# A change to a kernel

A Trainium2 kernel in raw Bass. Each change is traced through the code before it is run; then its result is given, and at the end why.

## The inputs

From the reference program:

~~~python
D_MODEL = 1024
BATCH = 1
SEQ = 512
DEPTH = 2
HEAD_DIM = 128
RET_HEADS = D_MODEL // (2 * HEAD_DIM)
RET_DK = HEAD_DIM
RET_DV = HEAD_DIM
HGRN_HEADS = D_MODEL // (2 * HEAD_DIM)
HGRN_DK = HEAD_DIM
HGRN_DV = HEAD_DIM
RET_WIDTH = RET_HEADS * RET_DV
HGRN_WIDTH = HGRN_HEADS * HGRN_DV
MIX_WIDTH = RET_WIDTH + HGRN_WIDTH
RET_QK_W = RET_HEADS * RET_DK
HGRN_QK_W = HGRN_HEADS * HGRN_DK
SPLIT_SIZES = (RET_QK_W, RET_QK_W, RET_WIDTH, RET_WIDTH,
               HGRN_QK_W, HGRN_QK_W, HGRN_WIDTH, HGRN_WIDTH)
IN_COLS = sum(SPLIT_SIZES)
D_FF = 2816
CONV_WIDTH = 3
CHUNK = 64
ROPE_BASE = 10000.0
EPS = 1e-6
N_MOD = 6
PLE_DIM = 256
HEAD_DIM_2 = 64
N_Q_HEADS = 16
N_KV_HEADS = 4
Q_PER_KV = N_Q_HEADS // N_KV_HEADS
WINDOW = 128
BLOCK = 128
ROPE_THETA = 10000.0
ATT_Q = N_Q_HEADS * HEAD_DIM_2
ATT_KV = N_KV_HEADS * HEAD_DIM_2
RW_HEADS = 16
RW_HEAD = 64
RW_DIM = RW_HEADS * RW_HEAD
DECAY_RANK = 64
ICLR_RANK = 64
GATE_RANK = 160
FFN_DIM = 2816
CONV_W = 3
def setup_inputs(seed=0):
    out = dict(first_inputs(seed))
    for name, value in second_inputs(seed + 1).items():
        if name != "x":
            out[name + "_2"] = value
    return out
def setup_inputs(seed=0):
    import zlib
    import numpy as np
    out = dict(_drawn_inputs(seed))
    spreads = {}
    factors = {'ret_norm_w': 6.259,
     'hgrn_norm_w': 5.295,
     'hgrn_lb_logits': 8.0,
     'norm2_w': 2.92,
     'conv_b': 8.0,
     'att_sinks_2': 4.739,
     'rw_gn_b_2': 4.947,
     'conv_b_2': 4.929}
    for name, (base, spread) in spreads.items():
        noise = np.random.default_rng([zlib.crc32(name.encode()), seed]).standard_normal(out[name].shape)
        drawn = base * np.exp(spread * noise) if base else spread * noise
        out[name] = __import__('jax').numpy.asarray(drawn.astype(out[name].dtype))
    for name, factor in factors.items():
        out[name] = (out[name] * factor).astype(out[name].dtype)
    return out
~~~

## The kernel

This version passes the check below. Parts that the changes do not touch are left out, as marked.

~~~python
from contextlib import ExitStack
import numpy as np
import concourse.bass as bass
from concourse import mybir
F32 = mybir.dt.float32
F32R = mybir.dt.float32r
I32 = mybir.dt.int32
ALU = mybir.AluOpType
ACT = mybir.ActivationFunctionType
AX = mybir.AxisListType
P = 128
D = 1024
S = 512
KD = D // P
DEPTH = 2
EPS = 1e-6
# ... lines 17 to 23 stand in the diff
        self.free = [sem(f"{name}_free{r}") for r in range(readers)]
        self.depth = depth
        self.claimed = self.made = 0
        self.got = [0] * readers
# ... lines 28 to 37 left out
    def get(self, eng, r=0):
# ... lines 39 to 44 left out
class Steps:
    def __init__(self, eng, own):
        self.eng, self.own, self.count, self.last = eng, own, 0, None
    def do(self, ins, signal=None):
        if signal is None:
            self.count += 1
            signal = (self.own, self.count)
        ins.then_inc(signal[0], 1)
        self.last = signal
        return signal
    def settle(self):
        if self.last is not None:
            self.eng.wait_ge(*self.last)
class Scope:
    def __init__(self, nc, ctx, tag):
        self.nc, self.ctx, self.tag, self.sems = nc, ctx, tag, []
    def sb(self, name, shape, dt=F32):
        return self.ctx.enter_context(self.nc.sbuf_tensor(f"{self.tag}_{name}", shape, dt))
    def ps(self, name, shape):
        return self.ctx.enter_context(self.nc.psum_tensor(f"{self.tag}_{name}", shape, F32))
    def sem(self, name):
        s = self.ctx.enter_context(self.nc.semaphore(f"{self.tag}_{name}"))
        self.sems.append(s)
        return s
    def flow(self, name, depth, readers=1):
        return Flow(self.sem, name, depth, readers)
    def clear(self):
        nc = self.nc
        engines = (nc.gpsimd, nc.vector, nc.scalar, nc.tensor, nc.sync)
        for i, s in enumerate(self.sems):
# ... lines 75 to 115 stand in the diff
        for k in range(ks):
# ... lines 117 to 119 left out
            pe.matmul(out, self.hi[:, s, a], hh[:, k0 + k, :], start=first and k == 0, stop=False)
            pe.matmul(out, self.hi[:, s, a], hl[:, k0 + k, :], start=False, stop=False)
            mm = pe.matmul(out, self.lo[:, s, a], hh[:, k0 + k, :], start=False, stop=last and k == ks - 1)
            if k == ks - 1:
                mm.then_inc(self.used, 1)
            yield k
    def project(self, pe, out, hh, hl, k0=0, first=True, last=True, between=None, ready=None):
        for k in self.blocks(pe, out, hh, hl, k0, first, last, ready):
            if between is not None:
                between(k)
    def project_tokens(self, pe, outs, hh, hl, u, cols, ready=None):
# ... lines 131 to 141 left out
        mm.then_inc(self.used, 1)
class Norm:
    def __init__(self, sc, h_hi, h_lo, sq, xn, h, acc, rstd):
        self.sq, self.xn, self.h, self.acc, self.rstd = sq, xn, h, acc, rstd
        self.hh, self.hl = h_hi, h_lo
        self.f_sq = sc.flow("norm_sq", 2)
        self.f_sum = sc.flow("norm_sum", 1)
        self.f_acc = sc.flow("norm_acc", 1)
        self.f_rstd = sc.flow("norm_rstd", 1)
        self.f_xn = sc.flow("norm_xn", 2)
        self.f_h = sc.flow("norm_h", 2)
        self.f_hi = sc.flow("norm_hi", KD)
        self.f_lo = sc.flow("norm_lo", KD)
# ... lines 155 to 165 left out
    def act_affine(self, st, scale, shift):
        for k in range(KD):
# ... lines 168 to 170 left out
            st.do(st.eng.activation(self.h[:, b, :], self.xn[:, b, :], ACT.Identity,
                                    scale=scale[:, k:k + 1], bias=bias), self.f_h.put())
# ... lines 173 to 184 left out
    def dve_normalise(self, st, x):
        self.f_rstd.get(st.eng)
        for k in range(KD + 1):
# ... lines 188 to 192 left out
            if k >= 1:
# ... lines 194 to 201 stand in the diff
                                       ALU.subtract), (self.f_h.free[0], k + 1))
# ... lines 203 to 208 left out
class Ada:
    def __init__(self, sc, bank, c_act, ones, units, slots=2):
        self.SLOTS = slots
        self.units, self.bank, self.c_act, self.ones = units, bank, c_act, ones
        self.raw = sc.sb("ada_raw", [P, self.SLOTS, D])
        self.rows = sc.sb("ada_rows", [P, 2, P])
        self.loaded = [sc.sem(f"ada_loaded{i}") for i in range(self.SLOTS)]
        self.scaled, self.summed, self.used = sc.sem("ada_scaled"), sc.sem("ada_summed"), sc.sem("ada_used")
        self.at = 0
    def load(self, sp, n):
        if n >= self.SLOTS:
            sp.wait_ge(self.summed, n - self.SLOTS + 1)
        sp.dma_start(self.raw[:, n % self.SLOTS, :], self.units[n]).then_inc(self.loaded[n % self.SLOTS], 16)
    def scale(self, st, n):
        s = n % self.SLOTS
        st.eng.wait_ge(self.loaded[s], 16 * (n // self.SLOTS + 1))
        w = self.raw[:, s, :].rearrange("p (k m) -> p k m", k=KD)
        c = self.c_act[:, :].unsqueeze(2).broadcast_to([P, KD, P])
        st.do(st.eng.tensor_tensor(w, w, c, ALU.mult), (self.scaled, n + 1))
    def add(self, st, n):
        st.eng.wait_ge(self.scaled, n + 1)
        if n >= 2:
            st.eng.wait_ge(self.used, n - 1)
        w = self.raw[:, n % self.SLOTS, :].rearrange("p (k m) -> p m k", k=KD)
        st.do(st.eng.tensor_reduce(self.rows[:, n % 2, :], w, AX.X, ALU.add), (self.summed, n + 1))
    def product(self, pe):
# ... lines 235 to 238 left out
        mm.then_inc(self.used, 1)
A_COLS = {"norm1": 8, "norm2": 8, "ret_w": 4, "hgrn_w": 4, "lb0": 4, "lb1": 4, "lsel": 1, "ada_b": 32, "ada_b_next": 16,
          "conv0": KF, "conv1": KF, "conv2": KF, "conv_b": KF}
RW = 1024
# ... lines 243 to 245 left out
def offsets(cols):
    at, out = 0, {}
# ... lines 248 to 255 left out
def prologue(nc, io, keep):
    with ExitStack() as ctx:
        sc = Scope(nc, ctx, "pro")
        bank = sc.ps("bank", [P, 512])
        ada = Ada(sc, bank, keep["c_act"], keep["ones"], [io["ada_first"][n] for n in range(16)], slots=8)
# ... lines 261 to 264 left out
        with nc.Block() as block:
# ... lines 266 to 276 left out
            def _(act):
                act.wait_ge(in_, 64)
                act.activation(e[:, :], keep["c_raw"][:, :], ACT.Exp, scale=-1.0).then_inc(sig, 1)
            @block.vector
            def _(dve):
# ... lines 282 to 291 left out
                for n in range(16):
                    ada.add(st, n)
                dve.wait_ge(ada.used, 16)
                st.do(dve.tensor_tensor(keep["mod_pre"][:, :], bank[:, 0:16], par[:, :], ALU.add))
            @block.gpsimd
            def _(pool):
                st = Steps(pool, pool_own)
                pool.wait_ge(c_made, 1)
                for n in range(16):
                    ada.scale(st, n)
            @block.tensor
            def _(pe):
                for _ in range(16):
                    ada.product(pe)
# ... lines 306 to 312 stand in the diff
        hh, hl = sc.sb("h_hi", [P, KD, S], F32R), sc.sb("h_lo", [P, KD, S], F32R)
        mh, ml = sc.sb("m_hi", [P, KD, S], F32R), sc.sb("m_lo", [P, KD, S], F32R)
        units = [(io["a_wv"][l, g, u], D) for g in range(2) for u in range(4)]
# ... lines 316 to 322 stand in the diff
        masks = sc.sb("masks", [P, LEVELS, P], I32)
        reset = sc.sb("reset", [P, S])
        scale1 = sc.sb("scale1", [P, KD])
        raw, sw = sc.sb("raw", [P, 2, S]), sc.sb("sw", [P, 2, S])
# ... lines 327 to 347 left out
        par_in, const_in = sc.sem("par_in"), sc.sem("const_in")
        par_made = sc.sem("par_made")
# ... lines 350 to 365 left out
        own_a, own_v, own_p = sc.sem("act_own"), sc.sem("dve_own"), sc.sem("pool_own")
        def ada_at(k):
            return k * 3 // 4
# ... lines 369 to 372 left out
        with nc.Block() as block:
            @block.sync
# ... lines 375 to 381 stand in the diff
                        sp.dma_start(decay[:, :, :], io["a_decay"]).then_inc(const_in, 16)
                        sp.dma_start(masks[:, :, :], io["a_masks"]).then_inc(const_in, 16)
                        sp.dma_start(reset[:, :], io["a_reset"]).then_inc(const_in, 16)
                    for k in range(32):
                        if 8 + ada_at(k) + 2 == n:
                            ada.load(sp, k)
            @block.gpsimd
# ... lines 389 to 398 stand in the diff
                st = Steps(act, own_a)
                def silu_parts(i, dst):
                    st.settle()
                    st.do(act.activation(dst, banks[i % 2][:, :], ACT.Copy))
# ... lines 403 to 405 left out
                    st.do(act.activation(sg[:, :], banks[i % 2][:, :], ACT.Tanh, scale=0.5), (p_free, i + 1))
                    st.settle()
                    st.do(act.activation(sg[:, :], sg[:, :], ACT.Identity, scale=0.5, bias=keep["eps"][:, 3:4]),
# ... lines 409 to 451 left out
                act.wait_ge(par_made, 1)
# ... lines 453 to 455 left out
                for n in range(8):
                    ws.high(st, n + 1)
                    if n % 4 == 3:
                        act.wait_ge(ws.used, n + 1)
# ... lines 460 to 463 left out
                for G in range(9):
                    J = G - 1
                    for u in range(3):
# ... lines 467 to 488 left out
                        act.wait_ge(ws.used, 8 + i + 1)
# ... lines 490 to 493 left out
                        elif G < 4:
# ... lines 495 to 499 left out
                            act.dma_start(sw[0:64, u, :], raw[64:128, u, :]).then_inc(sw_in[u], 16)
                            act.dma_start(sw[64:128, u, :], raw[0:64, u, :]).then_inc(sw_in[u], 16)
                        elif u == 0:
# ... lines 503 to 507 left out
                            if h == 0:
                                act.wait_ge(par_made, 2)
# ... lines 510 to 520 left out
            def _(pe):
# ... lines 522 to 545 left out
                def values(h):
                    at = [0, 512, 896, 1152]
# ... lines 548 to 665 left out
            def mask_scores(st, h):
# ... lines 667 to 669 left out
                at = [0, 512, 896, 1152]
                for j in range(4):
# ... lines 672 to 674 left out
                    src = banks[2 + j][:, 0:n] if j < 3 else banks[4][:, 256:384]
# ... lines 676 to 741 left out
            def keep_level(st, h, li):
# ... lines 743 to 745 left out
                src = banks[2 + f % 2][:, :].rearrange("p (c i) -> p c i", c=4)
# ... lines 747 to 771 left out
            def _(dve):
                st = Steps(dve, own_v)
                norm.dve_sums(st)
                dve.wait_ge(par_in, 16)
# ... lines 776 to 783 left out
                dve.wait_ge(const_in, 80)
# ... lines 785 to 836 left out
                dve.wait_ge(ada.used, 32)
                st.settle()
                st.do(dve.tensor_tensor(keep["mod"][:, :], banks[7][:, 0:32], cols("ada_b"), ALU.add))
                for n in range(KD):
                    dve.wait_ge(ws.used, first_out + n + 1)
# ... lines 842 to 844 left out
                                                   op0=ALU.mult, op1=ALU.add), (y_free, n + 1))
# ... lines 846 to 852 stand in the diff
        hh, hl = sc.sb("h_hi", [P, KD, S], F32R), sc.sb("h_lo", [P, KD, S], F32R)
# ... lines 854 to 860 stand in the diff
        scale2 = sc.sb("scale2", [P, KD])
        norm = Norm(sc, hh, hl, conv, y, sc.sb("nh", [P, 2, S]), sc.sb("nacc", [P, S]), sc.sb("nrstd", [P, S]))
        par_in, par_made = sc.sem("par_in"), sc.sem("par_made")
        a_made, conv_made, silu_made, y_made, v_free = (sc.sem("a_made"), sc.sem("conv_made"), sc.sem("silu_made"),
                                                        sc.sem("y_made"), sc.sem("v_free"))
        lo_made, out_free = sc.sem("y_lo_made"), sc.sem("out_free")
        own_a, own_v, own_p = sc.sem("act_own"), sc.sem("dve_own"), sc.sem("pool_own")
        def col(name, i):
            return par[:, A_AT[name][0] + i:A_AT[name][0] + i + 1]
        with nc.Block() as block:
            @block.sync
# ... lines 872 to 888 stand in the diff
                norm.act_sums(st, x, banks[6], keep["eps"][:, 0:1], ws)
                act.wait_ge(par_made, 1)
                norm.act_affine(st, scale2, keep["mod"][:, KD:2 * KD])
                for j in range(KF + 1):
                    if j < KF:
                        for u in range(2):
                            ws.high(st, 2 * j + u + 1 if 2 * j + u + 1 < 2 * KF else 0)
                        act.wait_ge(ws.used, 2 * j + 1)
# ... lines 897 to 899 left out
                        st.do(act.activation(a_in[:, j % 2, 2:S + 2], banks[j % 2][:, :], ACT.Copy), (a_made, j + 1))
# ... lines 901 to 925 left out
            def _(dve):
                st = Steps(dve, own_v)
                norm.dve_sums(st)
                dve.wait_ge(par_in, 16)
# ... lines 930 to 937 left out
                for j in range(KF + 1):
# ... lines 939 to 951 left out
                    if j >= 1:
                        i = j - 1
                        dve.wait_ge(silu_made, j)
                        dve.wait_ge(ws.used, 2 * j)
# ... lines 956 to 963 left out
                dve.wait_ge(ada.used, 16)
# ... lines 965 to 967 left out
                for n in range(KD):
                    dve.wait_ge(ws.used, 2 * KF + 3 * (n + 1))
# ... lines 970 to 982 left out
C = 64
NC = S // C
INV_LEVELS = (2, 4, 8, 16, 32)
def rope_tables(nc, io, keep):
    with ExitStack() as ctx:
        sc = Scope(nc, ctx, "rt")
# ... lines 989 to 993 left out
        hi = np.float32(6.28125)
        mid = np.float32(np.round((two_pi - float(hi)) * 2.0 ** 20) / 2.0 ** 20)
        low = np.float32(two_pi - float(hi) - float(mid))
# ... lines 997 to 1031 left out
def sigmoid_steps(st, dst, src, signal, half, bias=0.0, free=None):
    act = st.eng
    st.settle()
    st.do(act.activation(dst, src, ACT.Tanh, scale=0.5, bias=bias), free)
    st.settle()
    st.do(act.activation(dst, dst, ACT.Identity, scale=0.5, bias=half), signal)
def b_columns(par):
    def col(name, i):
        return par[:, B_AT[name][0] + i:B_AT[name][0] + i + 1]
# ... lines 1041 to 1047 stand in the diff
        par = sc.sb("par", [P, B_N])
        oh, ol = sc.sb("o_hi", [P, KD, S], F32R), sc.sb("o_lo", [P, KD, S], F32R)
# ... lines 1050 to 1056 stand in the diff
        s = sc.sb("s", [P, 3, 1024])
# ... lines 1058 to 1060 left out
        mx, nmx, es, den = (sc.sb("mx", [P, 3, 4]), sc.sb("nmx", [P, 3, 4]), sc.sb("es", [P, 3, 4]),
                            sc.sb("den", [P, 3, 4]))
        acc, rstd = sc.sb("acc", [P, S]), sc.sb("rstd", [P, S])
        norm = Norm(sc, hh, hl, raw, sw, rot, acc, rstd)
        par_in, const_in, par_made = sc.sem("par_in"), sc.sem("const_in"), sc.sem("par_made")
# ... lines 1066 to 1071 left out
        own_a, own_v, own_p = sc.sem("own_a"), sc.sem("own_v"), sc.sem("own_p")
        slot_unit = [4 + 2 + t // 2 for t in range(20)]
        T = 16
        with nc.Block() as block:
            @block.sync
# ... lines 1077 to 1083 stand in the diff
            @block.gpsimd
# ... lines 1085 to 1092 stand in the diff
                def exps(t):
# ... lines 1094 to 1101 left out
                def keep_transposed(t):
# ... lines 1103 to 1105 left out
                    for i in range(2):
                        st.settle()
                        st.do(act.activation(pt[:, t % 3, 512 * i:512 * (i + 1)], banks[4 + i][:, :], ACT.Copy),
# ... lines 1109 to 1120 left out
                act.wait_ge(par_in, 16)
                norm.act_affine(st, par[:, B_AT["norm_mix_pre"][0]:B_AT["norm_mix_pre"][1]], None)
                nr = 0
                for n in range(20):
# ... lines 1125 to 1128 left out
                    act.wait_ge(ws.used, n + 1)
# ... lines 1130 to 1217 left out
            def _(dve):
# ... lines 1219 to 1263 left out
                dve.wait_ge(const_in, 32)
# ... lines 1265 to 1284 left out
                for m in range(8):
                    dve.wait_ge(ws.used, 20 + m + 1)
                    dve.wait_ge(ga_made, m + 1)
                    st.settle()
                    st.do(dve.tensor_tensor(mixed[:, m, :], mixed[:, m, :], banks[2 + m % 2][:, :], ALU.mult),
                          (y_free, m + 1))
# ... lines 1291 to 1304 stand in the diff
        e0, e1, kn, yq = sc.sb("e0", [P, S]), sc.sb("e1", [P, S]), sc.sb("kn", [P, S]), sc.sb("yq", [P, S])
        gg, bonus = sc.sb("gg", [P, 2, S]), sc.sb("bonus", [P, 2, S])
        wa, gd = sc.sb("wa", [P, S]), sc.sb("gd", [P, 2, S])
        lr, g2 = sc.sb("lr", [P, 2, P]), sc.sb("g2", [P, 2, 2, P])
        halves = sc.sb("halves", [P, 16])
        at_, rt = sc.sb("at", [P, 2, S]), sc.sb("rt", [P, 2, S])
# ... lines 1311 to 1313 left out
        ec = sc.sb("ec", [P, 2, NC])
        rhs, uu, state = sc.sb("rhs", [P, C]), sc.sb("uu", [P, C]), sc.sb("state", [P, C])
        lm = sc.sb("lm", [P, 10, C])
        bones, reset = sc.sb("bones", [P, P]), sc.sb("reset", [P, S])
        par_in, const_in, low_in, par_made = sc.sem("par_in"), sc.sem("const_in"), sc.sem("low_in"), sc.sem("par_made")
        p_free, pd_free = sc.sem("p_free"), sc.sem("pd_free")
        pn_free = sc.sem("pn_free")
        z_free = sc.sem("z_free")
        wa_made, gd_made, lr_made, g_made = sc.sem("wa_made"), sc.sem("gd_made"), sc.sem("lr_made"), sc.sem("g_made")
# ... lines 1323 to 1335 left out
        own_a, own_v, own_p = sc.sem("own_a"), sc.sem("own_v"), sc.sem("own_p")
# ... lines 1337 to 1349 left out
        def read(name, p):
            e = place[name, p]
            return readers[order[e]], order[:e + 1].count(order[e])
# ... lines 1353 to 1359 left out
        with nc.Block() as block:
            @block.sync
# ... lines 1362 to 1368 stand in the diff
                        sp.dma_start(reset[:, :], io["b_reset"]).then_inc(const_in, 16)
                    if n >= 2 and (n - 2) % 3 == 0 and (n - 2) // 3 < PAIRS:
                        p = (n - 2) // 3
                        if p >= 2:
                            sp.wait_ge(g_made, p - 1)
                        sp.dma_start(lr[:, p % 2, :], io["b_wlr"][l, p]).then_inc(low_in, 16)
# ... lines 1375 to 1383 stand in the diff
                    e = place[name, p]
                    if e >= 2:
                        who = order[e - 2]
                        pe.wait_ge(readers[who], order[:e - 1].count(who))
# ... lines 1388 to 1424 left out
                for n in range(3):
                    ws.project(pe, claim("low", n), hh, hl)
                ws.project(pe, claim("k", 0), hh, hl)
                for p in range(PAIRS + 1):
                    steps = iter(range(24))
                    def chain_on(count=1):
                        if p:
                            for _ in range(count):
                                chain(p - 1, next(steps))
                    if p == PAIRS:
                        chain_on(24)
                    else:
                        if p == 0:
                            pe.wait_ge(wa_made, 1)
                        pe.wait_ge(low_in, 32 * (p + 1))
                        whole("w", p, lr[0:64, p % 2, :], wa[0:64, :], lr_made)
                        chain_on()
                        whole("a", p, lr[64:128, p % 2, :], wa[64:128, :], lr_made)
                        chain_on()
                        ws.project(pe, claim("r", p), hh, hl, between=lambda k: chain_on(1 + (k == 3)))
# ... lines 1445 to 1447 left out
                        ws.project(pe, claim("v", p), hh, hl, between=lambda k: chain_on(1 + (k in (2, 5))))
# ... lines 1449 to 1451 left out
                        pe.matmul(out, g2[:, p % 2, 0, :], gd[:, 0, :], start=True, stop=False)
                        chain_on()
                        pe.matmul(out, g2[:, p % 2, 1, :], gd[:, 1, :], start=False, stop=True).then_inc(g_made, 1)
# ... lines 1455 to 1507 left out
            def _(act):
                st = Steps(act, own_a)
                def copy_out(name, p, f, n):
                    act.wait_ge(ws.used, n + 1)
# ... lines 1512 to 1528 left out
                act.wait_ge(par_made, 1)
# ... lines 1530 to 1538 left out
                for p in range(PAIRS + 1):
# ... lines 1540 to 1589 left out
                    if p < PAIRS:
                        for j, dst in enumerate((vt, bt, ktt)):
                            act.wait_ge(tr_made, 3 * p + j + 1)
                            for i in range(4):
                                g, h = i // 2, i % 2
                                src = banks[4 - 2 * (j % 2) + g][0:C, :].rearrange("p (c h k) -> p c h k", c=4, h=2)[:, :, h, :]
# ... lines 1596 to 1608 left out
            def _(dve):
                st = Steps(dve, own_v)
                def do(ins, signal=None):
                    st.do(ins, signal)
                    st.settle()
# ... lines 1614 to 1632 left out
                dve.wait_ge(par_in, 16)
# ... lines 1634 to 1641 left out
                dve.wait_ge(const_in, 48)
# ... lines 1643 to 1743 left out
class PostNorm:
    def __init__(self, sc, y, sq, acc, rstd):
        self.y, self.sq, self.acc, self.rstd = y, sq, acc, rstd
        self.sq_made, self.sq_used = sc.sem("pn_sq_made"), sc.sem("pn_sq_used")
        self.sum_made, self.rstd_made = sc.sem("pn_sum_made"), sc.sem("pn_rstd_made")
# ... lines 1749 to 1771 left out
    def pe(self, pe, bank, ones):
        pe.wait_ge(self.sq_used, KD)
# ... lines 1774 to 1780 stand in the diff
        par = sc.sb("par", [P, B_N])
        units = []
# ... lines 1783 to 1789 stand in the diff
        acc, rstd = sc.sb("acc", [P, S]), sc.sb("rstd", [P, S])
        pn = PostNorm(sc, y_all, sq, acc, rstd)
        par_in, sig_made, g_free, y_free = sc.sem("par_in"), sc.sem("sig_made"), sc.sem("g_free"), sc.sem("y_free")
# ... lines 1793 to 1795 left out
        own_a, own_v, own_p = sc.sem("own_a"), sc.sem("own_v"), sc.sem("own_p")
        with nc.Block() as block:
# ... lines 1798 to 1810 stand in the diff
                ws.high(st, 0)
                for m in range(KD):
                    ws.high(st, 2 * m + 1)
                    act.wait_ge(ws.used, 2 * m + 1)
# ... lines 1815 to 1842 left out
            def _(dve):
# ... lines 1844 to 1850 left out
                for m in range(KD):
                    dve.wait_ge(sig_made, m + 1)
                    dve.wait_ge(ws.used, 2 * m + 2)
# ... lines 1854 to 1857 left out
                    st.do(dve.tensor_tensor(mixed[:, m, :], mixed[:, m, :], sig[:, m % 2, :], ALU.add), (m_made, m + 1))
                    st.settle()
                    st.do(dve.tensor_copy(mh[:, m, :], mixed[:, m, :]))
                    st.settle()
                    st.do(dve.tensor_tensor(ml[:, m, :], mixed[:, m, :], mh[:, m, :].bitcast(F32), ALU.subtract),
                          (ml_made, m + 1))
                dve.wait_ge(par_in, 16)
                for m in range(KD):
                    dve.wait_ge(ws.used, 16 + m + 1)
                    st.settle()
                    st.do(dve.tensor_copy(y_all[:, m, :], banks[4 + m % 2][:, :]), (z_made, m + 1))
# ... lines 1869 to 1871 left out
                pn.dve_add(st, x, par[:, B_AT["norm_mix_post"][0]:B_AT["norm_mix_post"][1]])
# ... lines 1873 to 1879 stand in the diff
        par = sc.sb("par", [P, B_N])
        col = b_columns(par)
# ... lines 1882 to 1888 stand in the diff
        conv = work[:, 4 * pad:4 * pad + 4 * S].rearrange("p (b s) -> p b s", b=4)
        down = work[:, 0:KD * S].rearrange("p (b s) -> p b s", b=KD)
        y = sc.sb("y", [P, 2, S])
        norm = Norm(sc, hh, hl, conv[:, 0:2, :], conv[:, 2:4, :], a_in[:, 0:2, 0:S], a_in[:, 2, 0:S], a_in[:, 3, 0:S])
        par_in, a_made, conv_made, gelu_made = sc.sem("par_in"), sc.sem("a_made"), sc.sem("conv_made"), sc.sem("gelu_made")
        lo_made, z_made, pads_made = sc.sem("y_lo_made"), sc.sem("z_made"), sc.sem("pads_made")
        own_a, own_v, own_p = sc.sem("own_a"), sc.sem("own_v"), sc.sem("own_p")
        sq, acc, rstd = sc.sb("sq", [P, S]), sc.sb("acc", [P, S]), sc.sb("rstd", [P, S])
        sq_made, acc_made, sum_made, r_made = sc.sem("sq_made"), sc.sem("acc_made"), sc.sem("sum_made"), sc.sem("r_made")
        with nc.Block() as block:
# ... lines 1899 to 1912 stand in the diff
                norm.act_sums(st, x, banks[6], keep["eps"][:, 0:1], ws)
                act.wait_ge(par_in, 16)
                norm.act_affine(st, par[:, B_AT["norm_ffn_pre"][0]:B_AT["norm_ffn_pre"][1]], None)
                for n in range(2 * KF + 2):
                    if n < 2 * KF:
                        if n + 1 < 2 * KF:
                            ws.high(st, n + 1)
                        act.wait_ge(ws.used, n + 1)
# ... lines 1921 to 1925 left out
                        st.do(act.activation(a_in[:, n % 4, 2:S + 2], banks[n % 2][:, :], ACT.Copy), (a_made, n + 1))
# ... lines 1927 to 1961 left out
            def _(dve):
                st = Steps(dve, own_v)
                def do(ins, signal=None):
                    st.do(ins, signal)
                    st.settle()
                norm.dve_sums(st)
                norm.dve_normalise(st, x)
                dve.wait_ge(par_in, 16)
# ... lines 1970 to 1991 left out
                for m in range(KD):
                    dve.wait_ge(ws.used, 2 * KF + 3 * (m + 1))
# ... lines 1994 to 2005 left out
# ... lines 2006 to 2012 stand in the diff
        par = sc.sb("par", [P, B_N])
        xh, xl = sc.sb("x_hi", [P, KD, S], F32R), sc.sb("x_lo", [P, KD, S], F32R)
# ... lines 2015 to 2021 stand in the diff
        par_in, ple_in, pl_made, xl_made = sc.sem("par_in"), sc.sem("ple_in"), sc.sem("pl_made"), sc.sem("xl_made")
        e_made, e_kept, g_free, sig_made, ge_made = (sc.sem("e_made"), sc.sem("e_kept"), sc.sem("g_free"),
                                                     sc.sem("sig_made"), sc.sem("ge_made"))
        own_a, own_v, own_p = sc.sem("own_a"), sc.sem("own_v"), sc.sem("own_p")
        def e_done(m):
            return (ws.used, m // 4 + 1) if m % 4 == 3 else (e_made, m - m // 4 + 1)
# ... lines 2028 to 2033 left out
        with nc.Block() as block:
            @block.sync
# ... lines 2036 to 2048 stand in the diff
                ws.high(st, 1)
                for m in range(KD):
                    act.wait_ge(*e_done(m))
                    st.settle()
                    st.do(act.activation(ge[:, m, :], banks[m % 2][:, :], ACT.Copy), (e_kept, m + 1))
                    if m == 3:
                        ws.high(st, 2)
                for m in range(KD):
                    ws.high(st, min(3 + m, len(units) - 1))
                    act.wait_ge(ws.used, 3 + m)
# ... lines 2059 to 2087 left out
            def _(dve):
                st = Steps(dve, own_v)
                def do(ins, signal=None):
                    st.do(ins, signal)
                    st.settle()
                dve.wait_ge(ple_in, 16)
                do(dve.tensor_copy(ph[:, :, :], ple[:, :, :]), (pl_made, 1))
                do(dve.tensor_tensor(plo[:, :, :], ple[:, :, :], ph[:, :, :].bitcast(F32), ALU.subtract), (pl_made, 2))
                for k in range(KD):
                    do(dve.tensor_copy(xh[:, k, :], x[:, k, :]))
                    do(dve.tensor_tensor(xl[:, k, :], x[:, k, :], xh[:, k, :].bitcast(F32), ALU.subtract), (xl_made, k + 1))
                dve.wait_ge(par_in, 16)
# ... lines 2100 to 2105 left out
                pn.dve_add(st, x, par[:, B_AT["norm_ple"][0]:B_AT["norm_ple"][1]])
# ... lines 2107 to 2117 stand in the diff
    ple_b(nc, io, keep, l)
def final_norm_a(nc, io, keep):
    with ExitStack() as ctx:
        sc = Scope(nc, ctx, "fn")
# ... lines 2122 to 2163 left out
def store(nc, io, keep):
    with ExitStack() as ctx:
        sc = Scope(nc, ctx, "st")
# ... lines 2167 to 2173 left out
def program(nc, io):
    with ExitStack() as ctx:
        sc = Scope(nc, ctx, "keep")
# ... lines 2177 to 2191 stand in the diff
    *b, k, n = w.shape
# ... lines 2193 to 2196 left out
def token_units(w, cols):
    *b, k, n = w.shape
    v = w.reshape(*b, k * cols // (D * P), D // cols, P, cols)
    return np.ascontiguousarray(np.swapaxes(v, -3, -2)).reshape(*b, k * cols // (D * P), P, D)
# ... lines 2201 to 2222 left out
def arrays_a(inp):
# ... lines 2224 to 2230 left out
    ada = tiles(inp["ada_w"])
# ... lines 2232 to 2255 left out
    io = {n[3:]: nc.dram_tensor(n, a.shape, mybir.dt.from_np(a.dtype), kind="ExternalInput").ap()
          for n, a in arrays.items()}
# ... lines 2258 to 2284 left out
def arrays_b(inp):
# ... lines 2286 to 2290 left out
    at = att_q + 2 * att_kv
    rw = w[:, :, at:at + 3 * RW + 288]
    rkv = [tiles(rw[:, :, i * RW:(i + 1) * RW]) for i in (1, 0, 2)]
    low = np.concatenate([rw[:, :, 3 * RW:], np.zeros((DEPTH, D, 96), np.float32)], -1)
    mu = g["rw_mu"]
    g2 = np.concatenate([g["rw_g2"], np.zeros((DEPTH, 96, RW), np.float32)], 1)
# ... lines 2297 to 2331 left out
~~~

## The check

Each version is built for the chip and then run in the instruction-level simulator with its race detector on. The run must end, and the outputs must be finite and agree with the reference within bounds. A version can fail by a data race, a semaphore race, a deadlock, NaN or inf, wrong values, a read of memory that it has not written, or a refusal by the build. The simulator fills memory that was never written with NaN and refuses most reads of bytes that still belong to an earlier tile.

## Change 1, to the kernel above

~~~diff
--- before.py
+++ after.py
@@ -17,7 +17,7 @@
 GN_EPS = 64e-5
 FF = 2816
 KF = FF // P
-SPLIT = 2
+SPLIT = 4
 class Flow:
     def __init__(self, sem, name, depth, readers=1):
         self.full = sem(f"{name}_full")
@@ -75,41 +75,49 @@
             engines[i % 5].sem_clear(s)
         self.nc.all_engine_barrier()
 class Weights:
-    def __init__(self, sc, units, raw=4):
-        self.units, self.ring = units, raw
-        self.raw = sc.sb("w_raw", [P, raw, D])
+    def __init__(self, sc, units, ring):
+        self.units = units
+        self.hi_in, self.lo_in = ring["hi_in"], ring["lo_in"]
+        self.base = list(ring["count"])
+        for n in range(len(units)):
+            ring["count"][n % SPLIT] += 16
         self.hi = sc.sb("w_hi", [P, SPLIT, D], F32R)
         self.lo = sc.sb("w_lo", [P, SPLIT, D], F32R)
-        self.loaded = [sc.sem(f"w_loaded{i}") for i in range(raw)]
-        self.hi_made = sc.sem("w_hi_made")
-        self.lo_made = sc.sem("w_lo_made")
+        self.neg_made = sc.sem("w_neg_made")
         self.used = sc.sem("w_used")
         self.hi_at = 0
         self.taken = 0
-    def load(self, sp, n):
+    def landed(self, n):
+        return self.base[n % SPLIT] + 16 * (n // SPLIT + 1)
+    def load_high(self, pool, n):
         src, width = self.units[n]
-        if n >= self.ring:
-            sp.wait_ge(self.lo_made, n - self.ring + 1)
-        sp.dma_start(self.raw[:, n % self.ring, 0:width], src).then_inc(self.loaded[n % self.ring], 16)
+        if n >= SPLIT:
+            pool.wait_ge(self.used, n - SPLIT + 1)
+        pool.dma_start(self.hi[:, n % SPLIT, 0:width], src).then_inc(self.hi_in[n % SPLIT], 16)
+    def add_raw(self, pool, n):
+        src, width = self.units[n]
+        pool.wait_ge(self.neg_made, n + 1)
+        pool.dma_start(self.lo[:, n % SPLIT, 0:width], src, accum_op=ALU.add).then_inc(self.lo_in[n % SPLIT], 16)
+    def begin(self, pool):
+        for n in range(SPLIT):
+            self.load_high(pool, n)
+        self.add_raw(pool, 0)
+        self.add_raw(pool, 1)
+    def feed(self, pool, n):
+        self.add_raw(pool, n - 2)
+        if n < len(self.units):
+            self.load_high(pool, n)
     def high(self, st, upto):
-        while self.hi_at <= min(upto, len(self.units) - 1):
+        while self.hi_at <= min(upto + 1, len(self.units) - 1):
             n, width = self.hi_at, self.units[self.hi_at][1]
             self.hi_at += 1
-            st.eng.wait_ge(self.loaded[n % self.ring], 16 * (n // self.ring + 1))
-            if n >= SPLIT:
-                st.eng.wait_ge(self.used, n - SPLIT + 1)
-            st.do(st.eng.activation(self.hi[:, n % SPLIT, 0:width], self.raw[:, n % self.ring, 0:width], ACT.Copy),
-                  (self.hi_made, n + 1))
-    def low(self, st, n):
-        width = self.units[n][1]
-        st.eng.wait_ge(self.hi_made, n + 1)
-        st.do(st.eng.tensor_tensor(self.lo[:, n % SPLIT, 0:width], self.raw[:, n % self.ring, 0:width],
-                                   self.hi[:, n % SPLIT, 0:width].bitcast(F32), ALU.subtract),
-              (self.lo_made, n + 1))
+            st.eng.wait_ge(self.hi_in[n % SPLIT], self.landed(n))
+            st.do(st.eng.activation(self.lo[:, n % SPLIT, 0:width], self.hi[:, n % SPLIT, 0:width].bitcast(F32),
+                                    ACT.Copy, scale=-1.0), (self.neg_made, n + 1))
     def take(self, pe):
         n = self.taken
         self.taken += 1
-        pe.wait_ge(self.lo_made, n + 1)
+        pe.wait_ge(self.lo_in[n % SPLIT], self.landed(n))
         return n % SPLIT
     def blocks(self, pe, out, hh, hl, k0=0, first=True, last=True, ready=None):
         s, ks = self.take(pe), self.units[self.taken - 1][1] // P
@@ -194,8 +202,7 @@
                 b = self.f_h.get(st.eng)
                 st.do(st.eng.tensor_copy(self.hh[:, k - 1, :], self.h[:, b, :]), self.f_hi.put())
     def pool(self, st, ws):
-        ws.low(st, 0)
-        ws.low(st, 1)
+        ws.begin(st.eng)
         for k in range(KD):
             st.eng.wait_ge(self.f_hi.full, k + 1)
             st.do(st.eng.tensor_tensor(self.hl[:, k, :], self.h[:, k % 2, :], self.hh[:, k, :].bitcast(F32),
@@ -306,7 +313,7 @@
         sc.clear()
 def mixer_a(nc, io, keep, l):
     with ExitStack() as ctx:
-        sc = Scope(nc, ctx, "ma")
+        sc = Scope(nc, ctx, f"ma{l}")
         x = keep["x"]
         banks = [sc.ps(f"bank{i}", [P, 512]) for i in range(8)]
         par = sc.sb("par", [P, A_N])
@@ -316,7 +323,7 @@
         units += [(io["a_wh"][l, g, n], D) for g in range(2) for n in range(12)]
         units += [(io["a_wo"][l, n], D) for n in range(KD)]
         first_out = 8 + 24
-        ws = Weights(sc, units)
+        ws = Weights(sc, units, keep["ring"])
         ada = Ada(sc, banks[7], keep["c_act"], keep["ones"], [io["ada"][l, n] for n in range(32)])
         cos, sin = sc.sb("cos", [P, S]), sc.sb("sin", [P, S])
         decay = sc.sb("decay", [P, HEADS, S])
@@ -375,7 +382,6 @@
             def _(sp):
                 sp.dma_start(par[:, :], io["a_par"][l]).then_inc(par_in, 16)
                 for n in range(len(units)):
-                    ws.load(sp, n)
                     if n == 3:
                         sp.dma_start(cos[:, :], io["a_cos"]).then_inc(const_in, 16)
                         sp.dma_start(sin[:, :], io["a_sin"]).then_inc(const_in, 16)
@@ -389,10 +395,10 @@
             def _(pool):
                 st = Steps(pool, own_p)
                 norm.pool(st, ws)
-                for n in range(2, len(units)):
-                    ws.low(st, n)
+                for n in range(4, len(units) + 2):
+                    ws.feed(pool, n)
                     for k in range(32):
-                        if 8 + ada_at(k) == n:
+                        if 8 + ada_at(k) == n - 2:
                             ada.scale(st, k)
             @block.scalar
             def _(act):
@@ -846,7 +852,7 @@
         sc.clear()
 def ffn_a(nc, io, keep, l):
     with ExitStack() as ctx:
-        sc = Scope(nc, ctx, "fa")
+        sc = Scope(nc, ctx, f"fa{l}")
         x = keep["x"]
         banks = [sc.ps(f"bank{i}", [P, 512]) for i in range(8)]
         par = sc.sb("par", [P, A_N])
@@ -854,7 +860,7 @@
         yh, yl = sc.sb("y_hi", [P, KF, S], F32R), sc.sb("y_lo", [P, KF, S], F32R)
         units = [(io["a_wgv"][l, n], D) for n in range(2 * KF)]
         units += down_units(io["a_wd"], l)
-        ws = Weights(sc, units)
+        ws = Weights(sc, units, keep["ring"])
         ada = Ada(sc, banks[7], keep["c_act"], keep["ones"], [io["ada"][l, 32 + n] for n in range(16)], slots=1)
         a_in = sc.sb("a_in", [P, 2, S + 2])
         conv, y = sc.sb("conv", [P, 2, S]), sc.sb("y", [P, 2, S])
@@ -872,17 +878,16 @@
             def _(sp):
                 sp.dma_start(par[:, :], io["a_par"][l]).then_inc(par_in, 16)
                 for n in range(len(units)):
-                    ws.load(sp, n)
                     if n >= 4 and n % 2 == 0 and (n - 4) // 2 < 16:
                         ada.load(sp, (n - 4) // 2)
             @block.gpsimd
             def _(pool):
                 st = Steps(pool, own_p)
                 norm.pool(st, ws)
-                for n in range(2, len(units)):
-                    ws.low(st, n)
-                    if n >= 3 and n % 2 == 1 and (n - 3) // 2 < 16:
-                        ada.scale(st, (n - 3) // 2)
+                for n in range(4, len(units) + 2):
+                    ws.feed(pool, n)
+                    if n >= 5 and n % 2 == 1 and (n - 5) // 2 < 16:
+                        ada.scale(st, (n - 5) // 2)
             @block.scalar
             def _(act):
                 st = Steps(act, own_a)
@@ -1041,7 +1046,7 @@
     return col
 def attention_b(nc, io, keep, l, hh, hl, mixed):
     with ExitStack() as ctx:
-        sc = Scope(nc, ctx, "at")
+        sc = Scope(nc, ctx, f"at{l}")
         x = keep["x"]
         half = keep["eps"][:, 3:4]
         banks = [sc.ps(f"bank{i}", [P, 512]) for i in range(8)]
@@ -1050,7 +1055,7 @@
         units = [(io["b_wk"][l, n], D) for n in range(2)] + [(io["b_wv"][l, n], D) for n in range(2)]
         units += [(io["b_wq"][l, n], D) for n in range(8)] + [(io["b_wga"][l, n], D) for n in range(8)]
         units += [(io["b_woa"][l, n], D) for n in range(8)]
-        ws = Weights(sc, units)
+        ws = Weights(sc, units, keep["ring"])
         raw, sw, rot = sc.sb("raw", [P, 2, S]), sc.sb("sw", [P, 2, S]), sc.sb("rot", [P, 2, S])
         kpad = sc.sb("kpad", [P, 2, P + S])
         v_tok = sc.sb("v_tok", [P, 4, 256])
@@ -1077,7 +1082,6 @@
             def _(sp):
                 sp.dma_start(par[:, :], io["b_par"][l]).then_inc(par_in, 16)
                 for n in range(len(units)):
-                    ws.load(sp, n)
                     if n == 1:
                         sp.dma_start(band[:, :], io["b_band"]).then_inc(const_in, 16)
                         sp.dma_start(sink[:, :], io["b_sink"][l]).then_inc(const_in, 16)
@@ -1085,8 +1089,8 @@
             def _(pool):
                 st = Steps(pool, own_p)
                 norm.pool(st, ws)
-                for n in range(2, len(units)):
-                    ws.low(st, n)
+                for n in range(4, len(units) + 2):
+                    ws.feed(pool, n)
             @block.scalar
             def _(act):
                 st = Steps(act, own_a)
@@ -1291,14 +1295,14 @@
         sc.clear()
 def rwkv_b(nc, io, keep, l, hh, hl, y_all):
     with ExitStack() as ctx:
-        sc = Scope(nc, ctx, "rw")
+        sc = Scope(nc, ctx, f"rw{l}")
         half = keep["eps"][:, 3:4]
         banks = [sc.ps(f"bank{i}", [P, 512]) for i in range(8)]
         par = sc.sb("par", [P, B_N])
         col = b_columns(par)
         units = [(io["b_wlow"][l, n], D) for n in range(3)]
         units += [(io["b_wrkv"][l, n], D) for n in range(3 * PAIRS)]
-        ws = Weights(sc, units, raw=3)
+        ws = Weights(sc, units, keep["ring"])
         z = sc.sb("z", [P, 2, S + 1])
         r, ks, v, kp = sc.sb("r", [P, S]), sc.sb("ks", [P, S]), sc.sb("v", [P, S]), sc.sb("kp", [P, S])
         lw, a, kt, cum = sc.sb("lw", [P, S]), sc.sb("a", [P, S]), sc.sb("kt", [P, S]), sc.sb("cum", [P, S])
@@ -1362,7 +1366,6 @@
             def _(sp):
                 sp.dma_start(par[:, :], io["b_par"][l]).then_inc(par_in, 16)
                 for n in range(len(units)):
-                    ws.load(sp, n)
                     if n == 1:
                         sp.dma_start(lm[:, :, :], io["b_lm"]).then_inc(const_in, 16)
                         sp.dma_start(bones[:, :], io["b_bones"]).then_inc(const_in, 16)
@@ -1375,9 +1378,9 @@
                         sp.dma_start(g2[:, p % 2, :, :], io["b_wg2"][l, p]).then_inc(low_in, 16)
             @block.gpsimd
             def _(pool):
-                st = Steps(pool, own_p)
-                for n in range(len(units)):
-                    ws.low(st, n)
+                ws.begin(pool)
+                for n in range(4, len(units) + 2):
+                    ws.feed(pool, n)
             @block.tensor
             def _(pe):
                 def claim(name, p):
@@ -1774,7 +1777,7 @@
         pe.matmul(bank[:, :], ones[:, :], self.acc[:, :], start=True, stop=True).then_inc(self.sum_made, 1)
 def mix_b(nc, io, keep, l, hh, hl, mixed, y_all):
     with ExitStack() as ctx:
-        sc = Scope(nc, ctx, "mx")
+        sc = Scope(nc, ctx, f"mx{l}")
         x = keep["x"]
         half = keep["eps"][:, 3:4]
         banks = [sc.ps(f"bank{i}", [P, 512]) for i in range(8)]
@@ -1783,7 +1786,7 @@
         for n in range(KD):
             units += [(io["b_wgb"][l, n], D), (io["b_wor"][l, n], D)]
         units += [(io["b_wout"][l, n], D) for n in range(KD)]
-        ws = Weights(sc, units)
+        ws = Weights(sc, units, keep["ring"])
         yh, yl = sc.sb("y_hi", [P, KD, S], F32R), sc.sb("y_lo", [P, KD, S], F32R)
         mh, ml = sc.sb("m_hi", [P, KD, S], F32R), sc.sb("m_lo", [P, KD, S], F32R)
         sig, sq = sc.sb("sig", [P, 2, S]), sc.sb("sq", [P, 2, S])
@@ -1798,13 +1801,11 @@
             @block.sync
             def _(sp):
                 sp.dma_start(par[:, :], io["b_par"][l]).then_inc(par_in, 16)
-                for n in range(len(units)):
-                    ws.load(sp, n)
             @block.gpsimd
             def _(pool):
-                st = Steps(pool, own_p)
-                for n in range(len(units)):
-                    ws.low(st, n)
+                ws.begin(pool)
+                for n in range(4, len(units) + 2):
+                    ws.feed(pool, n)
             @block.scalar
             def _(act):
                 st = Steps(act, own_a)
@@ -1873,7 +1874,7 @@
         sc.clear()
 def ffn_b(nc, io, keep, l):
     with ExitStack() as ctx:
-        sc = Scope(nc, ctx, "fb")
+        sc = Scope(nc, ctx, f"fb{l}")
         x = keep["x"]
         half = keep["eps"][:, 3:4]
         banks = [sc.ps(f"bank{i}", [P, 512]) for i in range(8)]
@@ -1882,7 +1883,7 @@
         hh, hl = sc.sb("h_hi", [P, KD, S], F32R), sc.sb("h_lo", [P, KD, S], F32R)
         yh, yl = sc.sb("y_hi", [P, KF, S], F32R), sc.sb("y_lo", [P, KF, S], F32R)
         units = [(io["b_wup"][l, n], D) for n in range(2 * KF)] + down_units(io["b_wd"], l)
-        ws = Weights(sc, units, raw=3)
+        ws = Weights(sc, units, keep["ring"])
         pad = S + 2
         work = sc.sb("work", [P, 4 * pad + 4 * S])
         a_in = work[:, 0:4 * pad].rearrange("p (b s) -> p b s", b=4)
@@ -1899,14 +1900,12 @@
             @block.sync
             def _(sp):
                 sp.dma_start(par[:, :], io["b_par"][l]).then_inc(par_in, 16)
-                for n in range(len(units)):
-                    ws.load(sp, n)
             @block.gpsimd
             def _(pool):
                 st = Steps(pool, own_p)
                 norm.pool(st, ws)
-                for n in range(2, len(units)):
-                    ws.low(st, n)
+                for n in range(4, len(units) + 2):
+                    ws.feed(pool, n)
             @block.scalar
             def _(act):
                 st = Steps(act, own_a)
@@ -2006,7 +2005,7 @@
         sc.clear()
 def ple_b(nc, io, keep, l):
     with ExitStack() as ctx:
-        sc = Scope(nc, ctx, "pl")
+        sc = Scope(nc, ctx, f"pl{l}")
         x = keep["x"]
         half = keep["eps"][:, 3:4]
         banks = [sc.ps(f"bank{i}", [P, 512]) for i in range(8)]
@@ -2015,7 +2014,7 @@
         ple = sc.sb("ple", [P, 2, S])
         ph, plo = sc.sb("p_hi", [P, 2, S], F32R), sc.sb("p_lo", [P, 2, S], F32R)
         units = [(io["b_wple"][l, n], D) for n in range(2)] + [(io["b_wpg"][l, n], D) for n in range(KD)]
-        ws = Weights(sc, units)
+        ws = Weights(sc, units, keep["ring"])
         ge, sig, sq = sc.sb("ge", [P, KD, S]), sc.sb("sig", [P, 2, S]), sc.sb("sq", [P, 2, S])
         acc, rstd = sc.sb("acc", [P, S]), sc.sb("rstd", [P, S])
         pn = PostNorm(sc, ge, sq, acc, rstd)
@@ -2036,13 +2035,11 @@
             def _(sp):
                 sp.dma_start(ple[:, :, :], io["b_p"][l]).then_inc(ple_in, 16)
                 sp.dma_start(par[:, :], io["b_par"][l]).then_inc(par_in, 16)
-                for n in range(len(units)):
-                    ws.load(sp, n)
             @block.gpsimd
             def _(pool):
-                st = Steps(pool, own_p)
-                for n in range(len(units)):
-                    ws.low(st, n)
+                ws.begin(pool)
+                for n in range(4, len(units) + 2):
+                    ws.feed(pool, n)
             @block.scalar
             def _(act):
                 st = Steps(act, own_a)
@@ -2107,11 +2104,11 @@
         sc.clear()
 def layer_b(nc, io, keep, l):
     with ExitStack() as ctx:
-        hh = ctx.enter_context(nc.sbuf_tensor("bh_hi", [P, KD, S], F32R))
-        hl = ctx.enter_context(nc.sbuf_tensor("bh_lo", [P, KD, S], F32R))
-        mixed = ctx.enter_context(nc.sbuf_tensor("mixed", [P, KD, S], F32))
+        hh = ctx.enter_context(nc.sbuf_tensor(f"bh{l}_hi", [P, KD, S], F32R))
+        hl = ctx.enter_context(nc.sbuf_tensor(f"bh{l}_lo", [P, KD, S], F32R))
+        mixed = ctx.enter_context(nc.sbuf_tensor(f"mixed{l}", [P, KD, S], F32))
         attention_b(nc, io, keep, l, hh, hl, mixed)
-        y_all = ctx.enter_context(nc.sbuf_tensor("y_all", [P, KD, S], F32))
+        y_all = ctx.enter_context(nc.sbuf_tensor(f"y_all{l}", [P, KD, S], F32))
         rwkv_b(nc, io, keep, l, hh, hl, y_all)
         mix_b(nc, io, keep, l, hh, hl, mixed, y_all)
     ffn_b(nc, io, keep, l)
@@ -2177,15 +2174,18 @@
         keep = {"x": sc.sb("x", [P, KD, S]), "c_raw": sc.sb("c_raw", [P, KD]), "c_act": sc.sb("c_act", [P, KD]),
                 "mod_pre": sc.sb("mod_pre", [P, 16]), "mod": sc.sb("mod", [P, 32]), "ones": sc.sb("ones", [P, P]),
                 "eye": sc.sb("eye", [P, P]), "eps": sc.sb("eps", [P, 4])}
+        keep["ring"] = {"hi_in": [ctx.enter_context(nc.semaphore(f"w_hi_in{i}")) for i in range(SPLIT)],
+                        "lo_in": [ctx.enter_context(nc.semaphore(f"w_lo_in{i}")) for i in range(SPLIT)],
+                        "count": [0] * SPLIT}
         prologue(nc, io, keep)
-        with nc.Fori(0, DEPTH) as l:
+        for l in range(DEPTH):
             mixer_a(nc, io, keep, l)
             ffn_a(nc, io, keep, l)
         final_norm_a(nc, io, keep)
         if "b_pos" in io:
             keep["b_cos"], keep["b_sin"] = sc.sb("b_cos", [P, S]), sc.sb("b_sin", [P, S])
             rope_tables(nc, io, keep)
-            with nc.Fori(0, DEPTH) as l:
+            for l in range(DEPTH):
                 layer_b(nc, io, keep, l)
         store(nc, io, keep)
 def tiles(w):
~~~

### Trace

1. The diff, in order.
   - `SPLIT` goes from 2 to 4.
   - `Weights` loses `raw`, `w_loaded*`, `w_hi_made` and `w_lo_made`. It gains the shared `hi_in`/`lo_in` semaphores, `base` and `neg_made`.
   - New methods are `landed`, `load_high`, `add_raw`, `begin` and `feed`; `high` and `take` change.
   - `Norm.pool` calls `ws.begin`.
   - Each layer scope gets a name containing `l` and passes `keep["ring"]`.
   - The sync blocks lose `ws.load`. The gpsimd blocks run `feed`, with `ada.scale` shifted.
   - `layer_b` names gain `l`. `program` creates eight semaphores and replaces both `nc.Fori` loops with `range`.

2. Operands. `load_high` moves an fp32 DRAM unit into `self.hi`, which is F32R, from the gpsimd queue. The Trainium skill's DMA page says that a float32r destination always casts and that casting and accumulating belong to SWDGE, so the issuing engine is right. ACT then writes `-hi` into `lo`, reading `hi.bitcast(F32)`; `hi` is already rounded, so the negation is exact. `add_raw` adds the same fp32 unit, leaving raw minus hi, as the old subtract did. Whether the builder takes cast and accumulation together is not stated; no printed line refuses it.

3. Does the accumulating DMA meet another access of its bytes? The DMA page warns that writes between its read and write are lost. `add_raw(n)` waits `neg_made >= n+1`, which ACT raises on completing the write of slot n%4. The next writer of that slot is the negation of n+4. It follows `hi_in` of load n+4, issued after `used >= n+1`. PE raises `used` only after `take` waited for `lo_in`. The chain closes the overlap in both directions.

4. Does PE read `hi` without its own wait? `take` waits only `lo_in[n%4]`. That DMA was issued after `neg_made`, which followed ACT's wait on `hi_in`. The order is transitive: load, negate, accumulate, matmul. Rewriting `hi` by n+4 waits `used >= n+1`, behind both ACT's read and PE's reads. Units 0 to 3 use fresh slots, and unit 4 waits `used >= 1`.

5. Persistent counts. A scope of 27 units adds 7*16=112 to slots 0, 1 and 2, and 6*16=96 to slot 3. The constructor does exactly that through `ring["count"][n % SPLIT] += 16`, after copying `base`. Unit 26 has slot 2 and waits base+16*7=base+112. Every scope begins again at slot 0, while `base` is kept per slot, so the uneven 27 does no harm. The ring semaphores are not in `sc.sems`, so `clear` leaves them alone. Python unrolling is required for these growing constants, and `range(DEPTH)` supplies it. Over 530 units in all, a slot ends near 16*133=2128.

6. Can two DMAs fill one wait? Load n+4 on `hi_in[n%4]` starts after unit n was used, and so after ACT's wait for n. Accumulate n+4 starts after the same event. At most one increment is in flight per semaphore, each worth a full 16.

7. Pool loop bounds. `begin` loads 0..3 and adds 0 and 1. `feed(4)` adds 2 and loads 4. With 40 units, `feed(39)` adds 37 and loads 39, `feed(40)` adds 38, and `feed(41)` adds 39. Ten units in `ple_b` end at `feed(11)`, adding 9. Nothing is missing or doubled.

8. Deadlock at the start. `add_raw(1)` needs `neg_made` 2. In `mix_b`, `ws.high(st, 0)` negates up to `upto + 1` = 1, so both exist. `ple_b` prints `high(st, 1)`, which covers 0..2, all loaded by `begin`. The calls inside `act_sums` are left out; the old `low(0)`/`low(1)` required the same two units.

9. Deadlock in the steady state. ACT before unit n calls `high(n+1)`, now reaching n+2. Load n+2 needs `feed(n+2)`: `add_raw(n)` needs unit n negated, already so, and then `used >= n-1`. The old code needed `used >= n` for unit n+1, so the demand on PE is weaker. In `mixer_a` at n=3, negating 5 needs `used >= 2`, while ACT's first evacuation waits for 4; PE supplies 2 without ACT's evacuation. At n=7, unit 9 needs `used >= 6`, after the first four were evacuated. PE's `take(n)` needs `add_raw(n)`, which is preceded by `load_high(n+1)` with `used >= n-2`. No cycle appears.

10. Ada. In `mixer_a`, scale k follows `feed(10+ada_at(k))`, whose load waits `used >= 7+ada_at(k)`. Formerly `low(8+ada_at(k))` needed unit 8+ada_at(k) high, which also waited `used >= 7+ada_at(k)`. The last one is k=31: 8+23=31, so n=33 of at most 41. In `ffn_a`, odd n from 5 to 35 gives 0..15. `ada.load` keeps its own `summed` wait and `scale` its `loaded` wait, so losing the raw pacing exposes no buffer.

11. Other pacing on SP. In `rwkv_b`, `lr`/`g2` for p=0 and 1 go out without a wait between them; both share `low_in`, and PE waits 32 for p=0. Can p=1's increments fill that wait? The old separators were waits on `lo_made`, which were not completions of the p=0 transfers either. The happens-before relation of these increments is therefore unaltered, though their spacing is tighter. From p=2, `g_made >= p-1` protects the slot reuse. A small doubt stays here.

12. Space. `hi`+`lo` grow from 16 to 32 KiB while `raw` frees 16 KiB, or 12 KiB where `raw=3`. Growth is thus 4 KiB in `rwkv_b` and `ffn_b`. For `ffn_b`: h 32, y 88, weights 32, `work` 16416 bytes, `y` 4, `sq`/`acc`/`rstd` 6, `x` 16, rope tables 4, ones/eye 1, plus small columns. That is about 200 KiB against roughly 208. For `rwkv_b` the printed tensors come near 176 KiB with lines 1311 to 1313 unseen; its total cannot be formed.

13. Names. Each scope carries `l`, so unrolled scopes do not repeat a name, and `bh{l}_hi`, `mixed{l}` and `y_all{l}` follow. Prologue, rope, final and store run once. Indices such as `[l, n]` accept an integer.

14. Weighing. No certain fault was found. The riskiest new access is the accumulating DMA into `lo`, closed by `pool.wait_ge(self.neg_made, n + 1)` before it and `pe.wait_ge(self.lo_in[n % SPLIT], self.landed(n))` after. Remaining risks are a build refusal of cast with accumulation or of space in `rwkv_b`, and the tighter `low_in` spacing. The forecast is a pass.

Verdict before the run: it passes the check (chance of passing: 73 in 100).

### Result

The version failed with a semaphore race.

~~~text
SemaphoreRace: PE (I-15600) waits for semaphore $182 rw0_low_in >= 32, which can be met by SP (I-15366) (incremented it to 16), SP (I-15367) (incremented it to 32) and also by SP (I-15368) (incremented it to 48), SP (I-15369) (incremented it to 64): on hardware the wait may pass after either.
~~~

## Trying a fix

PE's wait `low_in >= 32` is meant to count the `lr` and `g2` transfers of p=0, which the message puts at 16 and 32. SP's transfers of p=1 (48, 64) can fill it too. Step 11 saw the pair but let it pass. In `rwkv_b` the change removed `ws.load(sp, n)`, and with it the waits on `lo_made` between n=2 and n=5; SP now issues all four in a row. From p=2 on, `g_made >= p-1` protects the slot, yet leaves p=1's transfers free to be overtaken at PE's wait for 64. It is enough that each pair's increments are ordered after those already counted. A wait on SP for `32 * p` supplies that at every p; one semaphore per slot would need more lines. The printed waits for `const_in` count whole groups.

~~~diff
--- before.py
+++ after.py
@@ -1375,4 +1375,6 @@
                         if p >= 2:
                             sp.wait_ge(g_made, p - 1)
+                        if p >= 1:
+                            sp.wait_ge(low_in, 32 * p)
                         sp.dma_start(lr[:, p % 2, :], io["b_wlr"][l, p]).then_inc(low_in, 16)
                         sp.dma_start(g2[:, p % 2, :, :], io["b_wg2"][l, p]).then_inc(low_in, 16)
~~~

Before pair p is issued, exactly 32*p has been posted, all from earlier pairs, so the new increments follow everything that PE's wait for that count needs. SP's own wait depends only on transfers it has issued, so it adds no cycle, and no space or semaphore is added. The remaining risk is a second fault in `rwkv_b` or a later scope, since their new rings may not have been reached; a pass is likelier. Chance of passing: 77 in 100.

The patched version passed the check.

The run bears out both the fault and its cure: for p=1 and up, the pair's transfers start only once SP has seen `32 * p`. The message reported PE's wait for 32; no run tested alone the later waits, such as the one for 64, which the same lines cover. Given up is the overlap of one pair's transfers with the next pair's. The patched version was not run on a chip.

## Why change 1 failed

The deciding rule stands in the message and in the Trainium skill's DMA page: DMAs in flight on one semaphore can fill each other's count before the earlier has landed. A chip could therefore let PE read stale `lr`; not run. In the passing kernel, SP's wait for `lo_made` before p=1 implied `used >= 1`, but not that p=0 had landed. So the printed lines leave the same overlap on SP open there; PE, though, came to its wait behind its `take` of unit 3, whose load SP had issued after p=0's pair.

The trace in hindsight. Step 11 reached the right place and asked "can p=1's increments fill that wait?". It closed with "The happens-before relation of these increments is therefore unaltered", leaning on the old kernel instead of answering. As a general claim that is too broad: the removed `lo_made` waits did order SP's p=1 issue after earlier Pool work and after `used >= 1`. They did not order it after p=0's completions, as the step says, but that argued for a hazard, not for safety.

Step 6 had applied the right one-in-flight test, but only to `hi_in` and `lo_in`. Applied to `low_in`, it fails in the failing version and holds from pair to pair in the patched version. Step 14 then ranked `low_in` as "tighter" spacing behind build refusals.

To carry over. When a change removes waits from a queue that also issues other DMAs, recount every remaining DMA semaphore on which some wait counts only the earlier transfers: it is enough if, before the later ones are issued, something shows either that the counted ones have all arrived or that the consumer has passed its wait on them.
